# A change to a kernel

A Trainium2 kernel in raw Bass. Each change is traced through the code before it is run; then its result is given, and at the end why.

## The inputs

From the reference program:

~~~python
D_MODEL = 1024
BATCH = 1
SEQ = 256
DEPTH = 2
HEAD_DIM = 64
RET_HEADS = (3 * D_MODEL // 8) // HEAD_DIM
MOBA_HEADS = (3 * D_MODEL // 8) // HEAD_DIM
CONV_GROUPS = (D_MODEL // 4) // HEAD_DIM
RET_WIDTH = RET_HEADS * HEAD_DIM
MOBA_WIDTH = MOBA_HEADS * HEAD_DIM
CONV_WIDTH = CONV_GROUPS * HEAD_DIM
MIX_WIDTH = RET_WIDTH + MOBA_WIDTH + CONV_WIDTH
IN_WIDTH = 4 * RET_WIDTH + 3 * MOBA_WIDTH + 2 * CONV_WIDTH
D_FF = ((8 * D_MODEL // 3 + 255) // 256) * 256
RET_CHUNK = 256
RET_ROT_BASE = 10000.0
MOBA_BLOCK = 256
MOBA_TOPK = 3
MOBA_QBLOCK = 128
ROPE_THETA = 500000.0
ROPE_DIMS = HEAD_DIM // 4
CONV_KERNEL = 31
FFN_RES_WEIGHT = 0.5
EPS = 1e-6
PAD_MULT = 256
ROPE_DIM = HEAD_DIM // 4
Q_BLOCK = 128
NEG_INF = -1e30
RMS_EPS = 1e-6
NSA_HEADS = 4
NSA_CMP_LEN = 32
NSA_CMP_STRIDE = 16
NSA_CMP_HIDDEN = 128
NSA_SEL_LEN = 64
NSA_SEL_TOPK = 16
NSA_WINDOW = 512
NSA_FORCE_SCORE = 1e4
DIL_PATTERNS = ((128, 1), (512, 4), (2048, 16))
DIL_HEADS_PER_GROUP = 2
def setup_inputs(seed=0):
    out = dict(first_inputs(seed))
    for name, value in second_inputs(seed + 1).items():
        if name != "x":
            out[name + "_2"] = value
    return out
def setup_inputs(seed=0):
    import zlib
    import numpy as np
    out = dict(_drawn_inputs(seed))
    spreads = {}
    factors = {'ffn1_norm': 3.795,
     'conv_b': 2.842,
     'conv_ln_g': 5.642,
     'conv_ln_b': 6.081,
     'ffn2_norm': 5.314,
     'final_norm': 2.775,
     'norm_g_2': 3.057,
     'nsa_cmp_pe_2': 7.726}
    for name, (base, spread) in spreads.items():
        noise = np.random.default_rng([zlib.crc32(name.encode()), seed]).standard_normal(out[name].shape)
        drawn = base * np.exp(spread * noise) if base else spread * noise
        out[name] = jnp.asarray(drawn.astype(out[name].dtype))
    for name, factor in factors.items():
        out[name] = (out[name] * factor).astype(out[name].dtype)
    return out
~~~

## The kernel

This version passes the check below. Parts that the changes do not touch are left out, as marked.

~~~python
import concourse.bass as bass
from concourse import mybir
import numpy as np
from contextlib import ExitStack
F32 = mybir.dt.float32
F32R = mybir.dt.float32r
I32 = mybir.dt.int32
ALU = mybir.AluOpType
ACT = mybir.ActivationFunctionType
AX = mybir.AxisListType
P = 128
D = 1024
FF = 2816
# ... lines 14 to 20 stand in the diff
    for name, n in CONST_PARTS:
        out[name] = (at, n)
        at += n
    return out, at
def constants():
    cols, n = const_cols()
    c = np.zeros((P, n), np.float32)
    def put(name, a):
        o, w = cols[name]
        c[:, o:o + w] = np.asarray(a, np.float32).reshape(P, w)
    i = np.arange(P)[:, None]
    j = np.arange(P)[None, :]
    put("ident", np.eye(P))
    put("ones", np.ones((P, P)))
    m = np.zeros((P, 3, 2, P))
    for g, dil in enumerate((1, 4, 16)):
        off = (j >= i) if g == 0 else ((i - j) % dil == 0)
# ... lines 38 to 43 stand in the diff
    f = np.float32
    lg = np.log1p(-np.exp2(f(-5.0) - np.arange(6, dtype=np.float32))).astype(np.float32)
    dec = np.zeros((P, 6, 2 * P), np.float32)
# ... lines 47 to 86 left out
class Weights:
    def __init__(self, A):
        self.A, self.units, self.ada_at = A, [], 0
        ada = [0] * 5 + ADA_BY
        for si, kind in enumerate(SUBS):
# ... lines 92 to 97 left out
            elif kind in ("F1", "F2"):
                b = int(kind[1]) - 1
                W = A["ffn_w_in_2"][l, b]
# ... lines 101 to 112 left out
    def gemm(self, label, W, K, c0, w):
        nk = 4 if w > 256 else 8
        for k0 in range(0, K, nk):
            n = min(nk, K - k0)
            self.units.append(dict(kind="w", label=label, nk=n, w=w, per=2 if w > 256 else 4,
                                   src=[(wview(W, k0, n, c0, w), 0, w)]))
    def ada(self, upto, a, b):
        n = upto - self.ada_at
        for m in range(n):
# ... lines 122 to 124 left out
            W = self.A["ada_w_2"][l]
            self.units.insert(a + (b - a) * (2 * m + 1) // (2 * n) + m, dict(
                kind="a", label=None, nk=4, w=512, q=q, half=half,
                src=[(wview(W, 4 * half, 4, (6 * j + i) * 512, 512), 0, 512)]))
# ... lines 129 to 140 left out
    def mix1(self, l):
        A = self.A
        for n in ORDER1:
            self.gemm(n, A["w_in"][l], 8, *L1CH[n])
        W = A["w_out"][l]
# ... lines 146 to 149 left out
    def mix2(self, l, ada):
        A = self.A
        W = A["mix_w_in_2"][l]
# ... lines 153 to 161 left out
        for k0 in (0, 4):
            for h in range(2):
                self.units.append(dict(kind="w", label="wo2", nk=4, w=512, per=2,
                                       src=[(wview(A["mix_w_out_2"][l], k0, 4, 512 * h, 512), 0, 512)]))
        self.ada(ada, len(self.units) - 20, len(self.units) - 8)
class Memory:
    def __init__(self, nc, ctx):
        self.nc, self.top, self.end = nc, (nc.sbuf_base + 63) // 64 * 64, 0
        cols, NC = const_cols()
        self.cst = self.sb("cst", [P, NC])
        def C(name):
# ... lines 173 to 179 stand in the diff
        self.sin2 = C("sin2").rearrange("p (t f) -> p t f", t=2)
        self.cmpm = C("cmpm").rearrange("p (t n) -> p t n", t=2)
        self.cmp01 = C("cmp01").rearrange("p (t n) -> p t n", t=2)
        sb, at = self.sb, self.at
# ... lines 184 to 222 left out
        self.pt = [sb(f"pt{i}", [P, 768]) for i in range(2)]
        self.ptT = [sb(f"ptT{i}", [P, 768]) for i in range(2)]
        self.ym = sb("ym", [P, 2, D])
        self.small = sb("small", [P, 256])
# ... lines 227 to 231 left out
        self.qk = {n: sb("T" + n, [P, 3, S]) for n in ("rq", "rk")}
# ... lines 233 to 237 left out
        self.mv = sb("mv", [P, 2, 384])
# ... lines 239 to 245 left out
        self.qn = sb("qn", [P, 2, S])
        self.kd = sb("kd", [P, 4, S])
        self.vn = sb("vn", [P, 2, 2, 64])
        self.vd = sb("vd", [P, 2, 384])
        self.vf = sb("vf", [P, 2, 384])
        self.ng = sb("ng", [P, 2, 12])
# ... lines 252 to 263 left out
        ps = [ctx.enter_context(nc.psum_tensor(f"ps{i}", [P, 512], F32))[:, :] for i in range(4)]
        self.s45 = ctx.enter_context(nc.psum_tensor("s45", [P, 1024], F32))
        ps += [self.s45[:, 0:512], self.s45[:, 512:1024]]
        ps += [ctx.enter_context(nc.psum_tensor(f"ps{i}", [P, 512], F32))[:, :] for i in range(6, 8)]
        self.ps = ps
    def at(self, name, shape, dt, at):
        return self.nc.alloc_sbuf_tensor_at(name, shape, dt, offset=at)
    def sb(self, name, shape, dt=F32):
# ... lines 272 to 280 left out
        self.handle, self.engine, self.n, self.at = handle, engine, 0, {}
class Landed:
    def __init__(self, handle):
        self.handle, self.engine, self.n = handle, None, 0
class Signals:
    def __init__(self, sem):
        self.sub, self.turned, self.prod = (Sem(sem(n), "PE") for n in ("s_sub", "s_turned", "s_prod"))
        self.hi, self.act = (Sem(sem(n), "ACT") for n in ("s_hi", "s_act"))
        self.lo, self.vec = (Sem(sem(n), "DVE") for n in ("s_lo", "s_vec"))
        self.pow = Sem(sem("s_pow"), "POOL")
        self.raw = [Landed(sem(f"s_raw{i}")) for i in range(NR)]
        self.bias = [Landed(sem(f"s_bias{i}")) for i in range(2)]
        self.x = [Landed(sem(f"s_x{i}")) for i in range(2)]
        self.cst0, self.cst, self.rows1, self.rows2, self.misc, self.foxb, self.gain, self.out = (
            Landed(sem(n)) for n in ("s_cst0", "s_cst", "s_rows1", "s_rows2", "s_misc", "s_foxb", "s_gain", "s_out"))
# ... lines 296 to 301 left out
class Order:
    engine = None
# ... lines 304 to 308 left out
        self.free = [None] * 8
# ... lines 310 to 315 left out
        self.pt_free, self.ptT_free, self.zt_free = [None, None], [None, None], [None, None]
# ... lines 317 to 321 left out
    def new(self, sem, name):
        self.ids[name] = self.ids.get(name, 0) + 1
        return sem, (name, self.ids[name])
    def wait_ge(self, *events):
        for ev in events:
            if ev is None or self.count:
                continue
            sem, key = ev
            if sem.engine is None:
                value, at, who = key, key, sem
            else:
                (value, at), who = sem.at[key], sem.engine
            if self.seen.get(who, 0) < at:
                self.e.wait_ge(sem.handle, value)
                self.seen[who] = at
    def then_inc(self, ins, event):
        sem, key = event
        ins.then_inc(sem.handle, 1)
        self.place += 1
        if self.count:
            assert key not in sem.at, key
            sem.n += 1
            sem.at[key] = (sem.n, self.place)
# ... lines 345 to 402 left out
        done = (self.s.act if i >= 4 else self.s.vec, ("ada", q))
        self.sum_mod(q, b)
        self.keep_mod(q, s, i, b, done)
        self.free[b] = (self.s.vec, ("modsum", q)) if i in (2, 3) else done
# ... lines 407 to 438 left out
        done = self.new(self.s.act, "sq")
# ... lines 440 to 444 left out
        done = self.new(self.s.pow, "rr")
# ... lines 446 to 462 left out
        for n, (k, b, tk) in enumerate(p):
# ... lines 464 to 477 left out
        for n, (k, b, tk) in enumerate(p):
# ... lines 479 to 501 left out
        self.free[b] = (self.s.vec, ("scaled", s, 7))
# ... lines 503 to 542 left out
        done = self.new(self.s.vec, "x")
# ... lines 544 to 546 left out
        self.free[b] = self.xr[t, h] = done
    def add_part(self, t, h, b, tok, ga, done):
        pass
    def into_x(self, label, banks2, X, K, ready, ga, nx, hook, start=None, td=None):
        turned, p = nx is None, None
        for h in range(2):
# ... lines 553 to 561 left out
            if h == 0:
                b0 = b
# ... lines 564 to 636 left out
    def gate(self, t, b, w, tg, rs, done):
        pass
# ... lines 639 to 663 left out
    def scores(self, st):
        n = self.nstep
        self.nstep += 1
        st.i = n % 2
        if st.wide:
            st.base, st.bb = 0, (4, 5)
        else:
            st.base, st.bb = 512 * (n % 2), (4 + n % 2,)
        st.w = [w for name in st.need for w in st.rdy[name]] + st.w
# ... lines 673 to 685 stand in the diff
        st.blocks = []
        for sgm in st.segs:
            o = sgm["o"]
            for pi, (q, k, w) in enumerate(sgm["parts"]):
                for kb in range(w // P):
                    st.blocks.append((sgm, o, pi, kb))
                    o += P
        st.turned = {}
# ... lines 694 to 700 left out
        self.pt_free[st.i] = tk
    def turn_part(self, st, r0, n, tk, tc):
# ... lines 703 to 721 stand in the diff
    def job(self, label, done):
        self.jobs.append(dict(label=label, k=0, b=None, done=done))
# ... lines 724 to 738 left out
    def turn_y(self, k, after, pos, dst):
        b = self.next_t()
        tk, th, tl = self.new(self.s.turned, "y"), self.new(self.s.act, "y"), self.new(self.s.vec, "y")
        self.y_part(k, after, pos, dst, b, tk, th, tl)
        self.free[b] = tl
        self.y_turned = tk
# ... lines 745 to 761 stand in the diff
        self.rotate_part(z, cos, sin, n, half, after, done)
        self.rt_free = done
# ... lines 764 to 766 left out
    def heads_in(self, b, tk, zi, rot, rs):
        z = self.m.zt[zi]
        for t in range(2):
            r = self.new(self.s.act, "zin")
            self.rows_part(z[:, t, 0:384], b[t], 384, tk, rs, t, ACT.Copy, self.zt_free[zi], r)
            self.free[b[t]] = r
        if rot is not None:
# ... lines 774 to 782 stand in the diff
        for t in range(2):
            r = self.new(self.s.act, "rows")
            self.rows_part(dst[:, t, 0:w], b[t], w, tk, rs, t, f, None, r)
# ... lines 786 to 789 left out
    def mix1(self, l, nx):
        m, s = self.m, self.s
        rdy = {}
# ... lines 793 to 816 left out
        def q_done(n, zi, rot):
            def done(b, tk):
                r = self.heads_in(b, tk, zi, rot, True)
                def post():
                    rdy[n] = self.heads_out(m.qk[n], zi, r)
                self.posts.append((self.taken, post))
            return done
        def v_done(n, dst, f=ACT.Copy):
# ... lines 825 to 830 left out
        done = {"c": c_done, "mv": v_done("mv", m.mv), "rv": v_done("rv", m.rv), "rg": v_done("rg", m.rg, ACT.Silu)}
        zi = 0
        for n in ORDER1:
            if n not in done:
                done[n] = q_done(n, zi, rope if n[0] == "m" else ret)
                zi = 1 - zi
# ... lines 837 to 844 left out
        steps = []
        for h in range(6):
            lo = 64 * (h % 2)
# ... lines 848 to 854 stand in the diff
        tok = conv["tok"]
        normed = (s.act, ("normed", l))
# ... lines 857 to 882 left out
        for h in range(8):
            if h < 6:
                n = self.nstep
                self.nstep += 1
                b, at = 4 + n % 2, h % 4
# ... lines 888 to 891 left out
            if h > 1:
                hh = h - 2
                at, d, t2 = heads[hh]
# ... lines 895 to 919 left out
        self.pt_free = [tk, tk]
# ... lines 921 to 942 left out
    def mix2(self, l, a, nx):
        m, s = self.m, self.s
        rdy, kdr = {}, {}
        cst = (s.cst, 16)
# ... lines 947 to 957 left out
        def n1_done(b, tk):
# ... lines 959 to 967 left out
            def post():
                rdy["qn"], tkq = self.turn_heads(lambda i, t: z[:, t, i * P:(i + 1) * P], 2, m.qn, [rdy["ro"]])
                self.zt_free[0] = tkq
                for j in range(4):
                    b = self.next_t()
                    tk, kdr[j] = self.new(s.turned, "kd"), self.new(s.act, "kd")
                    self.turn_kd(l, j, b, tk, kdr[j])
                    self.free[b] = kdr[j]
# ... lines 976 to 986 stand in the diff
            rdy["dv"] = self.rows_out(m.vd, b, tk, 384, False)
        def fv_done(b, tk):
# ... lines 989 to 1012 left out
        self.job("n0", n0_done)
        self.job("n1", n1_done)
        self.job("dq", q_done("dq", 0, rope2))
        self.job("dk", q_done("dk", 1, rope2))
# ... lines 1017 to 1023 stand in the diff
            self.job("mg", mg_done(i))
        while "qn" not in rdy:
            self.fill()
        self.cmp_blocks(l, kdr)
# ... lines 1028 to 1036 left out
        self.free[b] = (s.act, ("hidT", l))
# ... lines 1038 to 1040 left out
        self.free[b] = (s.vec, ("vbd", l, 3))
# ... lines 1042 to 1049 left out
        self.pt_free[0] = (s.turned, ("cmpp", l))
        self.free[6] = (s.act, ("cmppT", l))
        self.fill()
# ... lines 1053 to 1059 stand in the diff
                lo = 64 * (h % 2)
# ... lines 1061 to 1071 stand in the diff
            for t in range(2):
                st = Step()
                st.wide = t == 1
                w = P * (t + 1)
                parts = []
                for g in range(3):
# ... lines 1078 to 1087 stand in the diff
        ndil = len(steps)
        forgot = {}
        for h in range(6):
            lo = 64 * (h % 2)
            buf = m.zt[h % 2][:, :, :].rearrange("p t n -> p (t n)")
            lb, fm = buf[:, 0:256].rearrange("p (t q) -> p t q", t=2), buf[:, 256:640]
# ... lines 1094 to 1100 stand in the diff
                b = self.next_t()
                st.foxw = forgot[h] = (s.vec, ("fm", l, h, 1))
                self.fox_matrix(l, h, b, lb, fm)
                self.free[b] = forgot[h]
            st.pre, st.need, st.rdy = (pre0, pre1), ("fq", "fk", "fv"), rdy
# ... lines 1106 to 1200 left out
        self.free[5] = (self.s.vec, "cols1")
# ... lines 1202 to 1230 left out
class Tensor(Order):
    engine = "PE"
# ... lines 1233 to 1261 left out
    def tail(self, t, two, b, X, k, K, ready):
# ... lines 1263 to 1275 left out
        if t == 0:
            self.then_inc(ins, (s.prod, ("tail", two[0][0])))
    def sum_mod(self, q, b):
# ... lines 1279 to 1281 left out
        self.then_inc(e.matmul(m.ps[b], m.onesr[:, :], m.acl[:, :], start=False, stop=True), (s.prod, ("red", q)))
# ... lines 1283 to 1292 left out
    def spread_rr(self, s, b):
        m = self.m
        self.wait_ge((self.s.vec, ("dg", s)), self.free[b])
        self.then_inc(self.e.matmul(m.ps[b][:, 0:S], m.ones, m.dg[:, :], start=True, stop=True),
# ... lines 1297 to 1305 left out
    def score_part(self, st):
        m = self.m
        self.wait_ge(*[self.free[b] for b in st.bb], *st.w)
        for sgm in st.segs:
            o = st.base + sgm["o"]
            for q, k, w in sgm["parts"]:
                ins = self.e.matmul(m.s45[:, o:o + w], q, k, start=True, stop=True)
                o += w
        self.then_inc(ins, st.scored)
    def turn_part(self, st, r0, n, tk, tc):
        m = self.m
        for i in range(n):
            sgm, o, _, _ = st.blocks[r0 + i]
            self.wait_ge(sgm["exp"], self.free[6])
            ins = self.transpose(m.ps[6][:, i * P:(i + 1) * P], m.pt[st.i][:, o:o + P])
        self.then_inc(ins, tk)
    def value_part(self, st):
        m = self.m
        for sgm in st.segs:
            idx = [i for i, bl in enumerate(st.blocks) if bl[0] is sgm]
            o = st.i * 128 + sgm["t"] * 64
            for n, i in enumerate(idx):
                _, _, pi, kb = st.blocks[i]
# ... lines 1329 to 1331 left out
        self.then_inc(ins, st.valued)
    def y_part(self, k, after, pos, dst, b, tk, th, tl):
        m = self.m
        self.wait_ge(*after, self.free[b])
        for i in range(2):
            for t in range(2):
# ... lines 1338 to 1344 stand in the diff
            for t in range(2):
                ins = self.transpose(m.ps[b][:, i * 256 + t * P:i * 256 + (t + 1) * P], z(b0 + i, t))
        self.then_inc(ins, tk)
# ... lines 1348 to 1361 left out
    def ret_scores(self, l, h, b, d, after, free, done):
# ... lines 1363 to 1367 left out
        ins = e.matmul(m.ps[b][:, 256:384], k[:, P:S], q[:, P:S], start=True, stop=True)
        self.then_inc(ins, (self.s.prod, ("rets", l, h)))
# ... lines 1370 to 1376 left out
    def turn_kd(self, l, j, b, tk, done):
        m = self.m
        self.wait_ge((self.s.vec, ("vn", l)), self.free[b])
        self.transpose(m.ps[b][:, 0:P], m.dup[:, 0, j, :])
        self.then_inc(self.transpose(m.ps[b][:, P:S], m.dup[:, 1, j, :]), tk)
    def fox_sums(self, l, b):
# ... lines 1383 to 1386 left out
        ins = e.matmul(m.ps[b][:, 8:14], m.tri[:, 0:P], m.logf[:, 1, :], start=False, stop=True)
        self.then_inc(ins, (self.s.prod, ("fsum", l)))
    def cmp_hidden(self, l, kv, b):
# ... lines 1390 to 1395 left out
        self.then_inc(ins, (self.s.prod, ("cmp1", l, kv)))
# ... lines 1397 to 1402 left out
    def cmp_kv(self, l, b):
# ... lines 1404 to 1408 left out
        ins = e.matmul(m.ps[b][:, 64:128], m.ptT[0][:, 256:384], m.w2d[:, l, 2, :], start=True, stop=True)
        self.then_inc(ins, (s.prod, ("kv", l)))
# ... lines 1411 to 1436 left out
        ins = e.matmul(m.ps[b][:, 128:256], lb[:, 1, :], m.tri[:, 0:P], start=False, stop=True)
        self.then_inc(ins, (self.s.prod, ("fmx", l, h)))
    def branch(self, j, hs, nk, kpos, br, banks):
        m, s, e, X = self.m, self.s, self.e, self.k.X
# ... lines 1441 to 1451 left out
class Scalar(Order):
    engine = "ACT"
    def begin(self):
        k, m, s, e = self.k, self.m, self.s, self.e
        e.dma_start(m.cst[:, 0:258], k.A["cst"][:, 0:258]).then_inc(s.cst0.handle, 16)
        for i, n in enumerate(("ffn1_norm", "mix_norm", "ffn2_norm")):
            e.dma_start(m.rows1[16 * i:16 * i + 16, :], k.A[n].rearrange("l (k p) -> (l k) p", p=P)).then_inc(s.rows1.handle, 16)
    def setup_parts(self, b):
# ... lines 1460 to 1464 left out
        self.wait_ge((s.vec, "angabs"), (s.cst, 16))
        self.then_inc(e.activation(m.cos1[:, :, :], m.an[2][:, :, :], ACT.Sin, scale=-1.0, bias=m.phalf[:, 1:2]),
# ... lines 1467 to 1471 left out
        ins = self.e.activation(m.wh[j % NH][:, 0:n], m.raw[u % NR][:, k0 * w:k0 * w + n], ACT.Copy)
        self.then_inc(ins, (s.hi, j))
    def split_acc(self, q):
        m, s = self.m, self.s
        self.wait_ge((s.vec, ("mac", q, 7)), (s.prod, ("red", q - 1)) if q else None)
        self.then_inc(self.e.activation(m.ach[:, :], m.acc[q % 2][:, :], ACT.Copy), (s.act, ("ach", q)))
    def keep_mod(self, q, s, i, b, done):
# ... lines 1479 to 1482 left out
        self.wait_ge((self.s.prod, ("red", q)), self.gab_free[s % 2])
        self.then_inc(self.e.activation(m.gaB[s % 2][:, o:o + 512], m.ps[b], ACT.Copy,
                                        scale=1.0 if s % 3 == 1 else 0.5), done)
# ... lines 1486 to 1496 left out
    def v_hi(self, k, b, tk, s, done):
        m = self.m
        self.wait_ge(tk, self.ada[s][3])
        for kk in range(2):
            ins = self.e.activation(m.vT[:, k + kk, :], m.ps[b][:, kk * 256:(kk + 1) * 256], ACT.Copy,
                                    scale=m.Gc[s % 2][:, k + kk:k + kk + 1])
# ... lines 1503 to 1506 left out
        ins = self.e.activation(m.xh[:, k, :], m.vT[:, k, :], ACT.Identity, bias=m.shc[s % 2][:, k:k + 1])
        self.then_inc(ins, (self.s.act, ("shh", s, k)))
    def gate(self, t, b, w, tg, rs, done):
        m = self.m
        self.wait_ge(tg, self.sg_free[t], self.rr_at if rs else None)
        if rs:
            ins = self.e.activation(m.sg[t][:, 0:w], m.ps[b][:, 0:w], ACT.Silu, scale=m.rr[:, t:t + 1])
        else:
            ins = self.e.activation(m.sg[t][:, 0:w], m.ps[b][:, 0:w], ACT.Silu)
        self.then_inc(ins, done)
    def h_part(self, c, i, b, tk, th, tl):
# ... lines 1518 to 1520 left out
        self.then_inc(self.e.activation(m.hTh[:, k:k + 2, :].rearrange("p k s -> p (k s)"), m.ps[b], ACT.Copy), th)
    def score_part(self, st):
# ... lines 1523 to 1530 stand in the diff
        self.wait_ge(tk, self.ptT_free[st.i])
        ins = self.e.activation(m.ptT[st.i][:, r0 * P:(r0 + n) * P], m.ps[6][:, 0:n * P], ACT.Copy)
        self.then_inc(ins, tc)
    def y_part(self, k, after, pos, dst, b, tk, th, tl):
# ... lines 1535 to 1543 stand in the diff
        self.wait_ge(tk, self.rr_at if rs else None, after)
        if rs:
            ins = self.e.activation(dst, m.ps[b][:, 0:w], f, scale=m.rr[:, t:t + 1])
        else:
            ins = self.e.activation(dst, m.ps[b][:, 0:w], f)
        self.then_inc(ins, done)
    def glu(self, b, tk, u):
        m = self.m
        for t in range(2):
            self.wait_ge(tk, self.rr_at, self.zt_free[0])
            self.then_inc(self.e.activation(m.zt[0][:, t, 0:256], m.ps[b[t]][:, 256:512], ACT.Sigmoid,
                                            scale=m.rr[:, t:t + 1]), (self.s.act, ("sigmoid", u[t][1])))
# ... lines 1556 to 1558 left out
        ins = self.e.activation(m.upad[:, :, 30:286], m.ps[b].rearrange("p (c s) -> p c s", c=2), ACT.Copy)
# ... lines 1560 to 1565 left out
    def conv_norm(self, l, i):
        m = self.m
        if i == 7:
            self.wait_ge((self.s.vec, ("cn", l, 6)))
            self.then_inc(self.e.activation(m.ym[:, :, 768:1024], m.yc[:, :, :], ACT.Silu), (self.s.act, ("normed", l)))
# ... lines 1571 to 1575 left out
    def nsa_rows(self, l, after):
        m = self.m
        self.wait_ge((self.s.vec, ("gatesin", l)))
        self.then_inc(self.e.activation(m.ng[:, :, :], m.ng[:, :, :], ACT.Sigmoid), (self.s.act, ("gates", l)))
# ... lines 1580 to 1588 left out
    def fox_rows(self, l, b, t, tk, done):
# ... lines 1590 to 1592 left out
        self.then_inc(self.e.activation(m.logf[:, t, :], m.ps[b][:, 384:390], ACT.Copy), done)
    def fox_forget(self, l, after):
# ... lines 1595 to 1597 left out
        self.then_inc(e.activation(ab, ab, ACT.Exp, scale=-1.0), (s.act, ("fexp", l)))
        self.wait_ge((s.act, ("fexp", l)))
        self.then_inc(e.activation(ab, ab, ACT.Ln, bias=1.0), (s.act, ("flog", l)))
    def cmp_hidden(self, l, kv, b):
        m = self.m
        self.wait_ge((self.s.prod, ("cmp1", l, kv)), self.pt_free[kv])
        self.then_inc(self.e.activation(m.pt[kv][0:15, 512:640], m.ps[b][0:15, 0:P], ACT.Silu), (self.s.act, ("hid", l, kv)))
# ... lines 1605 to 1610 left out
    def cmp_scores(self, l, qn):
        p15 = self.k.p15
        self.wait_ge((self.s.vec, ("cmpc", l)))
        self.then_inc(self.e.activation(p15, p15, ACT.Exp, scale=0.125), (self.s.act, ("cmpe", l)))
    def cmp_turn_p(self, l):
        m = self.m
        self.wait_ge((self.s.turned, ("cmpp", l)))
        self.then_inc(self.e.activation(m.ptT[0][:, 384:640], m.ps[6][:, 0:256], ACT.Copy), (self.s.act, ("cmppT", l)))
# ... lines 1619 to 1625 left out
        g = self.m.gts[:, t, br, 512 * hf:512 * hf + 512]
        self.wait_ge(after)
        self.then_inc(self.e.activation(g, g, ACT.Sigmoid), (self.s.act, ("gated", l, br, hf, t)))
# ... lines 1629 to 1635 stand in the diff
        m, s = self.m, self.s
        self.wait_ge((s.turned, "rows1"))
        self.then_inc(self.e.tensor_copy(m.cols1[:, :], m.ps[5][:, 0:104]), (s.vec, "cols1"))
    def setup_parts(self, b):
# ... lines 1640 to 1649 left out
        self.wait_ge((s.vec, "posf"), (s.cst, 16))
        for i in range(2):
            ins = e.tensor_scalar(m.an[0][:, i, :], m.inv, m.posf[:, i:i + 1], None, ALU.mult)
        self.wait_ge(self.own(ins, "turns"))
        magic = 12582912.0
        ins = e.tensor_scalar(a1, a0, float(np.float32(1 / (2 * np.pi))), magic, ALU.mult, ALU.add)
        self.wait_ge(self.own(ins, "turns"))
        ins = e.tensor_scalar(a1, a1, -magic, None, ALU.add)
        self.wait_ge(self.own(ins, "turns"))
# ... lines 1659 to 1661 left out
        for c in (c1, c2, c3):
            ins = e.scalar_tensor_tensor(out=a0, in0=a1, scalar=-c, in1=a0, op0=ALU.mult, op1=ALU.add)
            self.wait_ge(self.own(ins, "turns"))
        pi = float(np.nextafter(np.float32(np.pi), np.float32(0)))
        self.then_inc(e.tensor_scalar(a0, a0, pi, -pi, ALU.min, ALU.max), (s.vec, "angle"))
# ... lines 1667 to 1677 left out
        ins = self.e.tensor_tensor(m.wl[j % NH][:, 0:n], m.raw[u % NR][:, k0 * w:k0 * w + n], hi, ALU.subtract)
# ... lines 1679 to 1684 left out
        ins = self.e.scalar_tensor_tensor(out=a, in0=m.raw[u % NR][:, k * 512:k * 512 + 512], scalar=m.condT[:, kk:kk + 1],
                                          in1=a if kk else m.bt[q % 2][:, :], op0=ALU.mult, op1=ALU.add)
        self.then_inc(ins, (s.vec, ("mac", q, kk)))
    def split_acc(self, q):
        m, s = self.m, self.s
        self.wait_ge((s.act, ("ach", q)))
        self.then_inc(self.e.tensor_tensor(m.acl[:, :], m.acc[q % 2][:, :], m.ach[:, :].bitcast(F32), ALU.subtract),
                      (s.vec, ("acl", q)))
    def keep_mod(self, q, s, i, b, done):
# ... lines 1694 to 1698 left out
        self.wait_ge((self.s.prod, ("red", q)))
        ins = e.tensor_tensor(v, v, m.ident.unsqueeze(1).broadcast_to([P, 4, P]), ALU.mult)
        self.wait_ge(self.own(ins, "picked"))
        if i < 2:
            self.wait_ge(self.col_free[s % 2])
            self.then_inc(e.tensor_reduce(m.shc[s % 2][:, o:o + 4], v, AX.X, ALU.add), done)
# ... lines 1705 to 1710 left out
    def scale_part(self, summed, done):
        m, e = self.m, self.e
        self.wait_ge(*[self.sq[t, h] for t in range(2) for h in range(2)])
        ins = e.tensor_tensor(m.ms[:, 0:2], m.ssq[:, 0:2], m.ssq[:, 2:4], ALU.add)
        self.wait_ge(self.own(ins, "squares"))
        self.then_inc(e.tensor_scalar(m.ms[:, 2:4], m.ms[:, 0:2], 1.0 / D, EPS, ALU.mult, ALU.add), summed)
# ... lines 1717 to 1727 left out
        ins = self.e.tensor_tensor(m.vT[:, k:k + 2, :], m.ps[b].rearrange("p (k s) -> p k s", k=2),
                                   m.Gc[s % 2][:, k:k + 2].unsqueeze(2).broadcast_to([P, 2, S]), ALU.mult)
# ... lines 1730 to 1736 left out
    def shifted_hi(self, s, k, b):
        m = self.m
        v = m.vT[:, k, :]
        self.wait_ge((self.s.prod, ("spread", s)), self.v_at[k // 2])
# ... lines 1741 to 1744 left out
        ins = self.e.scalar_tensor_tensor(out=m.xl[:, k, :], in0=m.vT[:, k, :], scalar=m.shc[s % 2][:, k:k + 1],
                                          in1=m.xh[:, k, :].bitcast(F32), op0=ALU.add, op1=ALU.subtract)
        self.then_inc(ins, (self.s.vec, ("shl", s, k)))
    def add_part(self, t, h, b, tok, ga, done):
# ... lines 1749 to 1755 left out
        else:
            self.wait_ge(self.ada[ga[0]][4 + h])
            ins = e.tensor_tensor(m.ps[b], m.ps[b], m.gaB[ga[0] % 2][:, h * 512:(h + 1) * 512], ALU.mult)
            self.wait_ge(self.own(ins, "gained"))
# ... lines 1760 to 1772 left out
    def h_part(self, c, i, b, tk, th, tl):
        m = self.m
        k = 4 * c + i
        hi, lo = (a[:, k:k + 2, :].rearrange("p k s -> p (k s)") for a in (m.hTh, m.hTl))
# ... lines 1777 to 1822 stand in the diff
        self.then_inc(self.e.tensor_tensor(lo, self.m.ps[b], hi.bitcast(F32), ALU.subtract), tl)
    def rotate_part(self, z, cos, sin, n, half, after, done):
        m, e = self.m, self.e
        c = cos.unsqueeze(2).broadcast_to([P, 2, n, half])
# ... lines 1827 to 1833 left out
        self.wait_ge(self.own(e.tensor_tensor(r[3], x1, s, ALU.mult), "turned"))
        e.tensor_tensor(x1, r[0], r[1], ALU.subtract)
        self.then_inc(e.tensor_tensor(x2, r[2], r[3], ALU.add), done)
# ... lines 1837 to 1845 left out
    def tap(self, l, k, c, after, done):
        m, e = self.m, self.e
        w = m.cols2[:, (2 * l + c) * 31 + k:(2 * l + c) * 31 + k + 1]
        a, src = m.cacc[:, c, :], m.upad[:, c, k:k + 256]
# ... lines 1850 to 1855 left out
    def conv_norm(self, l, i):
# ... lines 1857 to 1871 left out
        if i == 1:
            self.wait_ge(self.own(e.tensor_scalar(s0, s0, 1.0 / 64, None, ALU.mult), "mean"))
# ... lines 1874 to 1876 left out
        elif i == 3:
            self.wait_ge(self.own(e.tensor_reduce(three(s1), z4, AX.X, ALU.add), "var"))
# ... lines 1879 to 1888 left out
    def ret_scores(self, l, h, b, d, after, free, done):
        m, e = self.m, self.e
        self.wait_ge((self.s.prod, ("rets", l, h)), free, (self.s.cst, 16))
# ... lines 1892 to 1900 left out
        ins = e.tensor_reduce(sm0.rearrange("p (t h) -> p t h", t=2), q.rearrange("p t (h e) -> p t h e", e=64), AX.X, ALU.add)
# ... lines 1902 to 1904 left out
        ins = e.tensor_tensor(g, g, y, ALU.mult)
        self.wait_ge(self.own(ins, "gated"), (s.pow, ("retrr", l, j)))
        ins = e.tensor_tensor(q.rearrange("p t (h e) -> p t h e", e=64), g.rearrange("p t (h e) -> p t h e", e=64),
                              sm2.rearrange("p (t h) -> p t h", t=2).unsqueeze(3).broadcast_to([P, 2, 2, 64]), ALU.mult)
# ... lines 1909 to 1913 left out
        for j, src in enumerate((z[:, :, 256:320], z[:, :, 320:384], z[:, :, 384:448], z1[:, :, 0:64])):
# ... lines 1915 to 1917 left out
        self.then_inc(e.tensor_copy(m.vn[:, :, 1, :], z1[:, :, 64:128]), (s.vec, ("vn", l)))
# ... lines 1919 to 1928 left out
        ins = e.tensor_scalar(lf, lf, 0.0, None, ALU.min)
        self.wait_ge(self.own(ins, "least"), (s.act, ("flog", l)))
        self.then_inc(e.tensor_tensor(lf, lf, ab, ALU.subtract), (s.vec, ("lf", l)))
    def fox_sums(self, l, b):
        m, s = self.m, self.s
        self.wait_ge((s.prod, ("fsum", l)))
        src = m.ps[b][:, 0:16].rearrange("p (t n) -> p t n", t=2)[:, :, 0:6]
        self.then_inc(self.e.tensor_copy(m.cq[:, :, :], src), (s.vec, ("cq", l)))
    def cmp_blocks(self, l, kdr):
        m, s, e = self.m, self.s, self.e
        e.memset(m.small[:, 128:192], 0.0)
        for kv in range(2):
            pe = m.cols3[:, (2 * l + kv) * 16:(2 * l + kv) * 16 + 16].unsqueeze(2)
            blk = m.ptT[kv][:, 0:240].rearrange("p (j n) -> p j n", j=16)
            src = m.kd[:, kv, 0:256].rearrange("p (n j b) -> p j n b", b=2, j=8)[:, :, :, 0]
# ... lines 1944 to 2007 left out
        ins = e.scalar_tensor_tensor(out=fm[:, P:3 * P], in0=m.ps[b][:, 0:256], scalar=m.cq[:, 1, h:h + 1], in1=m.causal,
                                     op0=ALU.subtract, op1=ALU.subtract)
# ... lines 2010 to 2013 left out
        done = (s.vec, ("gprod", l, hf, bi, t))
# ... lines 2015 to 2033 left out
    engine = "POOL"
# ... lines 2035 to 2037 left out
        ins = self.e.tensor_tensor(m.rr[:, :], m.ms[:, 2:4], m.phalf[:, 0:1].broadcast_to([P, 2]), ALU.pow)
# ... lines 2039 to 2049 left out
        ins = self.e.tensor_tensor(sm2, sm1, m.phalf[:, 0:1].broadcast_to([P, 4]), ALU.pow)
        self.then_inc(ins, (s.pow, ("retrr", l, j)))
class Sync(Order):
    engine = "SP"
    def begin(self):
        k, m, s, e = self.k, self.m, self.s, self.e
        A, cst = k.A, k.A["cst"]
# ... lines 2057 to 2078 left out
    def load(self, u, after):
# ... lines 2080 to 2085 left out
        for piece in un["src"]:
            src, c0, w = piece[:3]
            k0, k1 = piece[3:] if len(piece) > 3 else (0, un["nk"])
            self.e.dma_start(view[:, k0:k1, c0:c0 + w], src).then_inc(self.s.raw[u % NR].handle, 16)
    def bias_row(self, q, after):
# ... lines 2091 to 2096 left out
        src = self.k.A["ada_b_2"][l:l + 1, o:o + 512]
        self.e.dma_start(self.m.bt[q % 2][0:1, :], src).then_inc(self.s.bias[q % 2].handle, 16)
    def fox_forget(self, l, after):
        self.wait_ge(self.foxb_free)
        src = self.k.A["fox_f_bias_2"][l].partition_broadcast(P)
        self.e.dma_start(self.m.small[:, 208:214], src).then_inc(self.s.foxb.handle, 16)
    def load_w1(self, l, after):
        self.wait_ge(after)
        for kv in range(2):
            dst = self.m.w1b[kv][:, :].rearrange("p (j n) -> p j n", n=128)
            src = self.k.A["nsa_cmp_w1_2"][l, kv].rearrange("(j p) n -> p j n", p=P)
            self.e.dma_start(dst, src).then_inc(self.s.w1[kv].handle, 16)
    def load_gain(self, n):
        self.wait_ge(self.gab_free[0] if n else None)
        src = self.k.A["final_norm_g_2" if n else "final_norm"].partition_broadcast(P)
# ... lines 2112 to 2119 left out
class Kernel:
# ... lines 2121 to 2126 left out
        self.X, self.Y, self.Y1, self.H = (self.parts(*self.halves[n]) for n in ("x", "y", "y1", "h"))
        self.p15 = m.pt[0][:, 0:256].rearrange("p (t h n) -> p t h n", t=2, h=4)[:, :, :, 0:15]
    def parts(self, hi, lo):
# ... lines 2130 to 2133 left out
        for engine in (Tensor, Scalar, Vector, Pool, Sync):
# ... lines 2135 to 2156 left out
def kernel(**inputs):
# ... lines 2158 to 2163 left out
    for name, a in given.items():
        arrays[f"in_{name}"] = a
        A[name] = nc.dram_tensor(f"in_{name}", a.shape, mybir.dt.from_np(a.dtype), kind="ExternalInput").ap()
# ... lines 2167 to 2170 left out
~~~

## The check

Each version is built for the chip and then run in the instruction-level simulator with its race detector on. The run must end, and the outputs must be finite and agree with the reference within bounds. A version can fail by a data race, a semaphore race, a deadlock, NaN or inf, wrong values, a read of memory that it has not written, or a refusal by the build. The simulator fills memory that was never written with NaN and refuses most reads of bytes that still belong to an earlier tile.

## Change 1, to the kernel above

~~~diff
--- before.py
+++ after.py
@@ -14,7 +14,7 @@
 S = 256
 NEG = -1e30
 EPS = 1e-6
-CONST_PARTS = [("ident", 128), ("ones", 128), ("phalf", 2), ("masks", 3 * 256), ("causal", 256), ("decay", 6 * 256),
+CONST_PARTS = [("ident", 128), ("ones", 128), ("phalf", 2), ("masks", 3 * 256), ("masks0", 3 * 128), ("causal", 256), ("decay", 6 * 256),
                ("tri", 256), ("cos2", 16), ("sin2", 16), ("inv", 40), ("cmpm", 30), ("cmp01", 30)]
 def const_cols():
     at, out = 0, {}
@@ -38,6 +38,7 @@
         m[:, g, 0] = np.where(off, 0.0, NEG)
         m[:, g, 1] = np.where((j <= i) & ((i - j) % dil == 0), 0.0, NEG)
     put("masks", m)
+    put("masks0", m[:, :, 1])
     cm = np.zeros((P, 2, P))
     cm[:, 1] = np.where(j <= i, 0.0, NEG)
     put("causal", cm)
@@ -173,7 +174,7 @@
             o, w = cols[name]
             return self.cst[:, o:o + w]
         self.ident, self.ones, self.tri, self.phalf = C("ident"), C("ones"), C("tri"), C("phalf")
-        self.masks = C("masks").rearrange("p (g k) -> p g k", g=3)
+        self.masks, self.masks0 = C("masks"), C("masks0")
         self.causal, self.inv = C("causal"), C("inv")
         self.decay = C("decay").rearrange("p (h c) -> p h c", h=6)
         self.cos2 = C("cos2").rearrange("p (t f) -> p t f", t=2)
@@ -673,13 +674,11 @@
         st.scored = self.new(self.s.prod, "score")
         for sgm in st.segs:
             sgm["w"] = sum(w for _, _, w in sgm["parts"])
-            for name in ("sum", "neg", "rec"):
-                sgm[name] = self.new(self.s.vec, name)
-            sgm["max"] = self.new(self.s.vec, "max")
+            sgm["least"] = self.new(self.s.vec, "least")
             sgm["exp"] = self.new(self.s.act, "exp")
         self.score_part(st)
         for b in st.bb:
-            self.free[b] = st.segs[-1]["sum"]
+            self.free[b] = st.segs[-1]["least"]
     def score_part(self, st):
         pass
     def turn(self, st):
@@ -703,19 +702,18 @@
         pass
     def values(self, st):
         st.valued = self.new(self.s.prod, "value")
-        for sgm in st.segs:
-            sgm["out"] = self.new(self.s.vec, "out")
+        st.done = self.new(self.s.vec, "out")
         self.value_part(st)
         self.ptT_free[st.i] = st.valued
-        st.done = self.free[7] = st.segs[-1]["out"]
+        self.free[7] = st.done
     def value_part(self, st):
         pass
-    def pair_step(self, i, qT, kT, v, mask, outf, w, scale=0.125):
+    def pair_step(self, i, qT, kT, v, mask, col, w, scale=-0.125):
         st = Step()
         st.wide = False
         st.segs = [dict(t=0, o=0, parts=[(qT[:, 0:P], kT[:, 0:P], P)], mask=mask[:, P:2 * P] if mask is not None else None),
                    dict(t=1, o=P, parts=[(qT[:, P:S], kT[:, 0:S], S)], mask=mask)]
-        st.v, st.out, st.w, st.fox, st.foxw, st.scale, st.pre = (lambda pi, kb: v(kb)), outf, list(w), None, None, scale, None
+        st.v, st.col, st.w, st.fox, st.foxw, st.scale, st.pre = (lambda pi, kb: v(kb)), col, list(w), None, None, scale, None
         st.need, st.rdy, st.gate = (), None, None
         st.sm = self.m.small[:, 8 * (i % 8):8 * (i % 8) + 8]
         return st
@@ -745,17 +743,17 @@
         return tl
     def y_part(self, k, after, pos, dst, b, tk, th, tl):
         pass
-    def turn_heads(self, z, nb, dst, after):
+    def turn_heads(self, z, nb, dst, after, scale=1.0):
         out = []
         for b0 in range(0, nb, 2):
             b = self.next_t()
             n = min(2, nb - b0)
             tk, r = self.new(self.s.turned, "z"), self.new(self.s.act, "z")
-            self.heads_part(z, b0, n, dst, after, b, tk, r)
+            self.heads_part(z, b0, n, dst, after, scale, b, tk, r)
             self.free[b] = r
             out.append(r)
         return out, tk
-    def heads_part(self, z, b0, n, dst, after, b, tk, r):
+    def heads_part(self, z, b0, n, dst, after, scale, b, tk, r):
         pass
     def rotate(self, z, cos, sin, n, half, after):
         done = self.new(self.s.vec, "rot")
@@ -774,9 +772,9 @@
             cos, sin, half, w = rot
             r = self.rotate(z[:, :, 0:384].rearrange("p t (n f) -> p t n f", f=64), cos, sin, 6, half, [r, w])
         return r
-    def heads_out(self, dst, zi, after):
+    def heads_out(self, dst, zi, after, scale=1.0):
         z = self.m.zt[zi]
-        d, tk = self.turn_heads(lambda i, t: z[:, t, i * P:(i + 1) * P], 3, dst, [after])
+        d, tk = self.turn_heads(lambda i, t: z[:, t, i * P:(i + 1) * P], 3, dst, [after], scale)
         self.zt_free[zi] = tk
         return d
     def rows_out(self, dst, b, tk, w, rs, f=ACT.Copy):
@@ -848,7 +846,7 @@
             steps.append(self.pair_step(
                 h, m.qk["mq"][lo:lo + 64, h // 2, :], m.qk["mk"][lo:lo + 64, h // 2, :],
                 lambda kb, h=h: m.mv[:, kb, 64 * h:64 * h + 64], m.causal,
-                lambda t, h=h: m.ym[:, t, 384 + 64 * h:448 + 64 * h], rdy["mq"] + rdy["mk"] + rdy["mv"]))
+                384 + 64 * h, rdy["mq"] + rdy["mk"] + rdy["mv"]))
         self.attention(steps, step_fill)
         ymoba = steps[-1].done
         taps(31)
@@ -976,11 +974,11 @@
                 self.pt_free = [tk, tk]
             self.posts.append((self.taken, post))
         rope2 = (m.cos2, m.sin2, 8, cst)
-        def q_done(n, zi, rot):
+        def q_done(n, zi, rot, scale=1.0):
             def done(b, tk):
                 r = self.heads_in(b, tk, zi, rot, False)
                 def post():
-                    rdy[n] = self.heads_out(m.qk[n], zi, r)
+                    rdy[n] = self.heads_out(m.qk[n], zi, r, scale)
                 self.posts.append((self.taken, post))
             return done
         def dv_done(b, tk):
@@ -1017,7 +1015,7 @@
         for _ in range(6):
             self.fill()
         self.job("dv", dv_done)
-        self.job("fq", q_done("fq", 0, None))
+        self.job("fq", q_done("fq", 0, None, -0.125))
         self.job("fk", q_done("fk", 1, None))
         self.job("fv", fv_done)
         for i in range(6):
@@ -1053,7 +1051,6 @@
         self.cmp_values(l, rdy["gates"])
         self.ptT_free = [(s.prod, ("cmpv", l))] * 2
         self.free[7] = (s.vec, ("cmpy", l, 1))
-        ycur = {(t, h): (s.vec, ("cmpy", l, t)) for t in range(2) for h in range(4)}
         steps = []
         for which in range(2):
             for h in range(4):
@@ -1061,11 +1058,9 @@
                 st = self.pair_step(
                     len(steps), m.qn[lo:lo + 64, h // 2, :], m.kd[lo:lo + 64, 2 + which, :],
                     lambda kb, which=which: m.vn[:, kb, which, :], m.causal,
-                    lambda t, h=h: m.ym[:, t, 64 * h:64 * h + 64],
-                    rdy["qn"] + [kdr[2 + which], rdy["vn"]])
-                st.gate = lambda t, h=h, which=which: m.ng[:, t, 3 * h + 1 + which:3 * h + 2 + which]
-                st.before = lambda t, h=h: ycur[t, h]
-                st.after = lambda t, ev, h=h: ycur.update({(t, h): ev})
+                    64 * h, rdy["qn"] + [kdr[2 + which], rdy["vn"]])
+                st.gate = m.ng[:, :, 3 * h + 1 + which]
+                st.before = (lambda st=steps[h]: st.done) if which else (lambda: (s.vec, ("cmpy", l, 1)))
                 steps.append(st)
         nnsa = len(steps)
         for h in range(2):
@@ -1078,10 +1073,10 @@
                     hh = 2 * g + h
                     lo = 64 * (hh % 2)
                     parts.append((m.qk["dq"][lo:lo + 64, hh // 2, t * P:(t + 1) * P], m.qk["dk"][lo:lo + 64, hh // 2, 0:w], w))
-                st.segs = [dict(t=t, o=0, parts=parts, mask=m.masks[:, :, P:2 * P] if t == 0 else m.masks)]
+                st.segs = [dict(t=t, o=0, parts=parts, mask=m.masks if t else m.masks0)]
                 st.v = lambda pi, kb, h=h: m.vd[:, kb, 64 * (2 * pi + h):64 * (2 * pi + h) + 64]
-                st.out = lambda t, h=h: m.ym[:, t, 256 + 64 * h:320 + 64 * h]
-                st.w, st.fox, st.foxw, st.scale, st.pre, st.gate = [], None, None, 0.125, None, None
+                st.col = 256 + 64 * h
+                st.w, st.fox, st.foxw, st.scale, st.pre, st.gate = [], None, None, -0.125, None, None
                 st.need, st.rdy = ("dq", "dk", "dv"), rdy
                 st.sm = m.small[:, 8 * (len(steps) % 8):8 * (len(steps) % 8) + 8]
                 steps.append(st)
@@ -1094,7 +1089,7 @@
             st = self.pair_step(
                 len(steps), m.qk["fq"][lo:lo + 64, h // 2, :], m.qk["fk"][lo:lo + 64, h // 2, :],
                 lambda kb, h=h: m.vf[:, kb, 64 * h:64 * h + 64], None,
-                lambda t, h=h: m.ym[:, t, 384 + 64 * h:448 + 64 * h], [], scale=1.0)
+                384 + 64 * h, [], scale=1.0)
             def pre0(st, h=h, lb=lb):
                 self.fox_spread(l, h, lb, forgot[h - 2] if h > 1 else self.zt_free[h])
             def pre1(st, h=h, lb=lb, fm=fm):
@@ -1338,7 +1333,7 @@
                 ins = self.transpose(m.ps[b][:, i * 256 + t * P:i * 256 + (t + 1) * P],
                                      m.ym[:, t, k[i] * P:(k[i] + 1) * P])
         self.then_inc(ins, tk)
-    def heads_part(self, z, b0, n, dst, after, b, tk, r):
+    def heads_part(self, z, b0, n, dst, after, scale, b, tk, r):
         m = self.m
         self.wait_ge(*after, self.free[b])
         for i in range(n):
@@ -1523,8 +1518,8 @@
         m = self.m
         for sgm in st.segs:
             t, d = sgm["t"], m.pt[st.i][:, sgm["o"]:sgm["o"] + sgm["w"]]
-            self.wait_ge(sgm["neg"])
-            self.then_inc(self.e.activation(d, d, ACT.Exp, bias=st.sm[:, 2 + t:3 + t], scale=st.scale,
+            self.wait_ge(sgm["least"])
+            self.then_inc(self.e.activation(d, d, ACT.Exp, bias=st.sm[:, t:t + 1], scale=-1.0,
                                             accum_out=st.sm[:, 4 + t:5 + t]), sgm["exp"])
     def turn_part(self, st, r0, n, tk, tc):
         m = self.m
@@ -1535,9 +1530,10 @@
         hi = self.k.halves[dst][0][:, pos:pos + 2, :].rearrange("p k s -> p (k s)")
         self.wait_ge(tk)
         self.then_inc(self.e.activation(hi, self.m.ps[b], ACT.Copy), th)
-    def heads_part(self, z, b0, n, dst, after, b, tk, r):
+    def heads_part(self, z, b0, n, dst, after, scale, b, tk, r):
         self.wait_ge(tk)
-        ins = self.e.activation(dst[:, b0:b0 + n, :].rearrange("p k s -> p (k s)"), self.m.ps[b][:, 0:n * 256], ACT.Copy)
+        ins = self.e.activation(dst[:, b0:b0 + n, :].rearrange("p k s -> p (k s)"), self.m.ps[b][:, 0:n * 256], ACT.Copy,
+                                scale=scale)
         self.then_inc(ins, r)
     def rows_part(self, dst, b, w, tk, rs, t, f, after, done):
         m = self.m
@@ -1629,7 +1625,7 @@
 class Vector(Order):
     engine = "DVE"
     def own(self, ins, name):
-        ev = self.new(self.s.vec, name)
+        ev = self.new(self.s.vec, "own " + name)
         self.then_inc(ins, ev)
         return ev
     def begin(self):
@@ -1777,46 +1773,37 @@
         self.wait_ge(th)
         self.then_inc(self.e.tensor_tensor(lo, m.ps[b], hi.bitcast(F32), ALU.subtract), tl)
     def score_part(self, st):
-        m, e = self.m, self.e
+        m = self.m
         for sgm in st.segs:
             o, w, t = sgm["o"], sgm["w"], sgm["t"]
-            d, src = m.pt[st.i][:, o:o + w], m.s45[:, st.base + o:st.base + o + w]
-            mx, neg = st.sm[:, t:t + 1], st.sm[:, 2 + t:3 + t]
-            self.wait_ge(st.scored, self.pt_free[st.i], (self.s.cst, 16))
-            if st.fox is None and len(sgm["mask"].shape) == 2:
-                ins = e.tensor_tensor_reduce(d, src, sgm["mask"], 1.0, -3e38, ALU.add, ALU.max, mx)
-                self.then_inc(ins, sgm["sum"])
-                self.wait_ge(sgm["sum"])
-            else:
-                if st.fox is None:
-                    n = sgm["mask"].shape[2]
-                    ins = e.tensor_tensor(d.rearrange("p (g k) -> p g k", k=n), src.rearrange("p (g k) -> p g k", k=n),
-                                          sgm["mask"], ALU.add)
-                else:
-                    self.wait_ge(st.foxw)
-                    ins = e.scalar_tensor_tensor(out=d, in0=src, scalar=0.125, in1=st.fox(t), op0=ALU.mult, op1=ALU.subtract)
-                self.then_inc(ins, sgm["sum"])
-                self.wait_ge(sgm["sum"])
-                self.then_inc(e.tensor_reduce(mx, d, AX.X, ALU.max), sgm["max"])
-                self.wait_ge(sgm["max"])
-            self.then_inc(e.tensor_scalar(neg, mx, -st.scale, None, ALU.mult), sgm["neg"])
-            self.wait_ge(sgm["exp"])
-            self.then_inc(e.reciprocal(st.sm[:, 6 + t:7 + t], st.sm[:, 4 + t:5 + t]), sgm["rec"])
+            self.wait_ge(st.scored, self.pt_free[st.i], (self.s.cst, 16), st.foxw)
+            ins = self.e.tensor_tensor_reduce(m.pt[st.i][:, o:o + w], m.s45[:, st.base + o:st.base + o + w],
+                                              sgm["mask"] if st.fox is None else st.fox(t), st.scale, 3e38,
+                                              ALU.add, ALU.min, st.sm[:, t:t + 1])
+            self.then_inc(ins, sgm["least"])
     def value_part(self, st):
         m, e = self.m, self.e
-        for sgm in st.segs:
-            t = sgm["t"]
-            r, at = st.sm[:, 6 + t:7 + t], st.i * 128 + t * 64
-            o = m.ps[7][:, at:at + 64]
-            self.wait_ge(st.valued, sgm["rec"])
-            if st.gate is None:
-                self.then_inc(e.tensor_scalar(st.out(t), o, r, None, ALU.mult), sgm["out"])
-                continue
-            f = m.small[:, 80 + t:81 + t]
-            self.wait_ge(self.own(e.tensor_tensor(f, r, st.gate(t), ALU.mult), "weight"), st.before(t))
-            ins = e.scalar_tensor_tensor(out=st.out(t), in0=o, scalar=f, in1=st.out(t), op0=ALU.mult, op1=ALU.add)
-            self.then_inc(ins, sgm["out"])
-            st.after(t, sgm["out"])
+        at, c = st.i * 128, slice(st.col, st.col + 64)
+        t0, n = st.segs[0]["t"], len(st.segs)
+        r = st.sm[:, 6:6 + n]
+        self.wait_ge(st.segs[-1]["exp"])
+        ins = e.reciprocal(r, st.sm[:, 4 + t0:4 + t0 + n])
+        self.wait_ge(self.own(ins, "inverse"))
+        if n == 1:
+            self.wait_ge(st.valued)
+            ins = e.tensor_scalar(m.ym[:, t0, c], m.ps[7][:, at + 64 * t0:at + 64 * t0 + 64], r, None, ALU.mult)
+        elif st.gate is None:
+            self.wait_ge(st.valued)
+            ins = e.tensor_tensor(m.ym[:, :, c], m.ps[7][:, at:at + 128].rearrange("p (t e) -> p t e", t=2),
+                                  r.unsqueeze(2).broadcast_to([P, 2, 64]), ALU.mult)
+        else:
+            f = m.small[:, 80:82]
+            self.wait_ge(self.own(e.tensor_tensor(f, st.gate, r, ALU.mult), "weight"), st.before(), st.valued)
+            for t in range(2):
+                y = m.ym[:, t, c]
+                ins = e.scalar_tensor_tensor(out=y, in0=m.ps[7][:, at + 64 * t:at + 64 * t + 64], scalar=f[:, t:t + 1], in1=y,
+                                             op0=ALU.mult, op1=ALU.add)
+        self.then_inc(ins, st.done)
     def y_part(self, k, after, pos, dst, b, tk, th, tl):
         hi, lo = (a[:, pos:pos + 2, :].rearrange("p k s -> p (k s)") for a in self.k.halves[dst])
         self.wait_ge(th)
~~~

### Trace

1. Hunks in order.
- `CONST_PARTS` gains `masks0`, 384 columns after `masks`; `constants()` fills it from `m[:, :, 1]`.
- `self.masks` becomes flat [P,768], `masks0` is [P,384].
- `scores`: events `sum`, `neg`, `rec`, `max` go; `least` comes. Banks 4/5 are released by the last segment's `least`.
- `values`: one `st.done` instead of an `out` per segment; it frees bank 7.
- `pair_step`: `col` replaces `outf`, scale is -0.125.
- `turn_heads`, `heads_part`, `heads_out` carry a scale; `fq` uses -0.125.
- NSA steps: `st.gate` is [P,2], `before` a lambda, `ycur` gone. Dilated steps: flat masks, `st.col`. Fox steps: scale 1.0.
- ACT exp: bias `st.sm[:, t:t+1]`, scale -1.0.
- `own` prefixes its names with "own ".
- DVE `score_part` and `value_part` are rewritten.

2. Constants. `m` is (P,3,2,128), so `m[:, :, 1]` is (P,3,128), and `put` reshapes it to 384. The flat `masks` order is g, then half, then j. A dilated t=1 row has parts of width 256 for g=0,1,2, so column 256g+128·half+j meets the matching mask. For t=0, w=128 and the row is 384 wide, against `masks0`. Shapes agree. The early ACT load covers `cst[:, 0:258]`, which is ident, ones and phalf (128+128+2); the insertion lies after it. The remaining load is in a left-out part of `Sync.begin`, as is whether it names its end column. Growth is 1536 bytes per partition; the total cannot be formed from the printed lines.

3. Sign algebra, ordinary steps. Does a negative scale turn masked entries into the minimum? The call is `(d, src, mask, st.scale, 3e38, ALU.add, ALU.min, sm[t])`. If the result is (src+mask)·scale, unmasked d = -s/8 and masked d = +1.25e29. The minimum is -max(s)/8. ACT then forms exp(-d + least) = exp(s/8 - max/8), and masked entries give exp(-1.25e29)=0. The other reading, src·scale+mask, would leave -1e30 as the minimum and break every masked row. The old factor 1.0 does not separate the two, and the Trainium skill does not say which applies. The argument position alone leaves this open; the constants chosen (mask still -1e30 with -0.125, fox prescaled with 1.0) need the first reading.

4. Fox. Before, d = 0.125·src - fox. Now `fq` is copied out of PSUM with -0.125, so src = -qk/8, and d = src + fox = -(qk/8 - fox). `fm` subtracts `m.causal`, so masked fox is +1e30, giving exp(-1e30)=0. The factor is 1.0, under which either reading agrees. `fq` goes through `q_done("fq", 0, None, -0.125)`, then `heads_out`, `turn_heads` and `heads_part`. Both the PE and the ACT definition take the new argument in the same position. `fk`, `dq`, `dk` and `qn` keep the default 1.0. The power of two is exact.

5. Operands. `src` is the one PSUM input and the mask or fox the SBUF one; the PSUM page's limit of one PSUM tensor input for VectorE holds. The 768-wide read spans banks 4 and 5, both waited for through `st.scored`. A non-wide pair uses columns 0:128 and 128:384 of its bank. In `value_part` the two-segment form reads `m.ps[7][:, at:at+128]` as [P,2,64] against a broadcast of r, [P,2,64]; the output `m.ym[:, :, c]` has the same shape.

6. Event names. Could `least` disagree between engines? `fox_forget` on DVE calls `own(ins, "least")`. With the old `own` this would advance the DVE's `ids["least"]` alone, so ACT and DVE would name different events. The new `"own " + name` keeps the two counters apart. Every engine calls `scores` and `values`, so `least`, `exp` and `out` advance equally.

7. First NSA steps. For which=0, h=0, `steps` is empty; is `steps[h]` an IndexError? The conditional evaluates only `(lambda: (s.vec, ("cmpy", l, 1)))`. At which=1, h=0, `steps` has four entries and steps[0] is the same head's earlier step. The default binds it, and its `done` is set before step 4's values. Head 3, last trip, binds steps[3]. The `cmpy` event for t=1 follows the t=0 one in DVE order.

8. Small columns. Step i uses 8·(i%8). ACT reads columns 0/1 and writes 4/5; DVE writes 6/7. For a dilated t=1 step, t0=1, n=1: the reciprocal reads `sm[:, 5:6]`, which `accum_out` at 4+t wrote, and writes 6:7. The PSUM slice is at+64, where PE puts o = st.i·128+64. The last segment's `exp` covers the first through ACT's queue and `s_act` count. Reusing columns 0/1 eight steps later follows the wait on `st.segs[-1]["exp"]` in step i's values, provided the left-out `attention` lags fewer than eight steps.

9. Same-engine reads. The vector page warns that a [P,1] statistic read by the next op without a semaphore is stale. The reciprocal's result is used after the wait on own "inverse"; f after own "weight"; `least` is read only by ACT after its wait. Rewriting `f` at columns 80:82 in the next gated step follows a later "inverse" wait on the same `s_vec`, which lies past the previous `done`. `ym` for which=1 is read after `before()`.

10. Removed waits. DVE formerly waited for `sum` and for `exp` inside `score_part`. The `exp` wait moves to `value_part`. Does overwriting `pt[st.i]` need it? The write waits `pt_free[st.i]`, a PE turn event, and PE waited `sgm["exp"]`. Both segment reads of the score bank precede the last `least`. The fox `fm` rewrite for h follows the reads of h-2 on the same queue, with DVE's wait on its own "inverse" in an earlier step's values between them. `lb` is guarded by `forgot[h - 2]`. The `gates` wait comes earlier, through `cmp_values(l, rdy["gates"])`. Any left-out use of `ycur` or `sgm["sum"]` is not visible.

11. Bank 7. PE's next values rely on `self.free[7] = st.done`, which is the increment on the last DVE read in each of the three branches, so both halves have been read. No cycle appears: scored, least, exp, turned, valued, done runs forward.

12. Weighing. No certain fault is found. The riskiest new access is ACT's bias read of `st.sm[:, t:t+1]`, closed by `self.wait_ge(sgm["least"])`. The remaining doubts are the factor's place in the reduce instruction, which would give wrong values, and the unseen space total. The forecast is a pass.

Verdict before the run: it passes the check (chance of passing: 83 in 100).

### Result

The version passed the check. It also gave the right result on a Trainium2 chip.

## Why change 1 passed

A near version failed with a data race:

~~~text
PsumBankConflict: PSUM bank conflict (core 0): DVE READ(s45) and the earlier PE WRITE(s45) both use PSUM bank 4, partitions 0-31, and nothing orders them: the earlier instruction is PE instruction #1082 and engine DVE is only synchronized with PE instructions through #1081.
Prior Instruction I-9938 :  PE Matmult out=[dt.float32@s45_set+128:[[1024, 128], [1, 256]]] in=[dt.float32@Tmk_124_set:[[768, 64], [1, 256]], dt.float32@Tmq_123_set+128:[[768, 64], [1, 128]]] start_tensor_calc=True stop_tensor_calc=True tile_size=(64, 128) tile_position=(0, 0)  update:S[s_prod]++1
[cut]
~~~

From that version to this one:

~~~diff
--- before.py
+++ after.py
@@ -672,7 +672,7 @@
             st.base, st.bb = 512 * (n % 2), (4 + n % 2,)
         st.w = [w for name in st.need for w in st.rdy[name]] + st.w
+        st.scored = self.new(self.s.prod, "score")
         for sgm in st.segs:
             sgm["w"] = sum(w for _, _, w in sgm["parts"])
-            sgm["scored"] = self.new(self.s.prod, "score")
             sgm["least"] = self.new(self.s.vec, "least")
             sgm["exp"] = self.new(self.s.act, "exp")
@@ -1307,5 +1307,5 @@
                 ins = self.e.matmul(m.s45[:, o:o + w], q, k, start=True, stop=True)
                 o += w
-            self.then_inc(ins, sgm["scored"])
+        self.then_inc(ins, st.scored)
     def turn_part(self, st, r0, n, tk, tc):
         m = self.m
@@ -1626,5 +1626,5 @@
     engine = "DVE"
     def own(self, ins, name):
-        ev = self.new(self.s.vec, name)
+        ev = self.new(self.s.vec, "own " + name)
         self.then_inc(ins, ev)
         return ev
@@ -1777,5 +1777,5 @@
         for sgm in st.segs:
             o, w, t = sgm["o"], sgm["w"], sgm["t"]
-            self.wait_ge(sgm["scored"], self.pt_free[st.i], (self.s.cst, 16), st.foxw)
+            self.wait_ge(st.scored, self.pt_free[st.i], (self.s.cst, 16), st.foxw)
             ins = self.e.tensor_tensor_reduce(m.pt[st.i][:, o:o + w], m.s45[:, st.base + o:st.base + o + w],
                                               sgm["mask"] if st.fox is None else st.fox(t), st.scale, 3e38,
~~~

The easiest place to break is an ordinary pair step. Both segments share one score bank: the t=0 matmul fills 128 columns and the t=1 matmul fills the next 256. `score_part` on PE increments only after the segment loop, `self.then_inc(ins, st.scored)`, and DVE waits `st.scored` before its first `tensor_tensor_reduce`. Every matmul of the step is therefore ordered before any read of the bank.

The near version incremented `sgm["scored"]` per segment and DVE waited only for its own. The message fits this exactly. PE #1082 writes `s45_set+128` with 256 columns from `Tmq_123_set+128`, the t=1 matmul of a moba head, while DVE is ordered only through #1081, likely the t=0 matmul. The DVE read is not printed as an instruction; it is likely the t=0 reduce. Its columns are disjoint, but the PSUM page states that a TensorE write and a VectorE access to one bank × quadrant collide whatever the addresses. That page, with the message, decides the case.

The `"own " + name` line guards a different risk: `fox_forget` calls `own(ins, "least")` on DVE alone, which would shift that engine's `least` numbering. Its failure was not run separately.

The trace in hindsight. The forecast was right. Recounted: 3·128·4 = 1536 bytes, 3·256 = 768 columns, 1e30·0.125 = 1.25e29.

Step 6 closes the naming risk properly. Step 5 comes nearest the central one, but says "both waited for through `st.scored`" only of the 768-wide read. It never asks whether the t=0 read of a pair can meet the t=1 matmul in the same bank, which is the near version's fault, so the main risk closes only in passing.

The result settles step 3's doubt, (src + mask)·scale, and step 2's space and constant load. Steps 7 (order of the `cmpy` events), 8 (lag of `attention`) and 10 (the `gates` wait, other uses of `ycur`) rested on left-out lines; the pass shows no failure there.

To carry over. When events are merged or split over segments that share a PSUM bank, check that the reader's first wait covers the last matmul into that bank, even when the columns are disjoint.
